# A change to a kernel

A Trainium2 kernel in raw Bass. Each change is traced through the code before it is run; then its result is given, and at the end why.

## The inputs

From the reference program:

~~~python
D_MODEL = 1024
BATCH = 1
SEQ = 1024
DEPTH = 1
D_MIX = 2 * D_MODEL
D_CONV = D_MIX // 2
D_LRU = D_MIX - D_CONV
CONV_GROUPS = 8
LRU_HEADS = 8
LRU_HEAD_DIM = D_LRU // LRU_HEADS
CONV_KERNEL = 31
SHORT_CONV = 4
LRU_C = 8.0
D_IN = 3 * D_CONV + 2 * D_LRU
EPS = 1e-6
GRID_W = 64
CTX_LEN = 256
N_MIXERS = 2
M_HEADS = 4
M_DV = D_MODEL // M_HEADS
M_DK = M_DV // 2
M_CHUNK = 128
M_PROJ = 2 * M_HEADS * M_DK + 2 * M_HEADS * M_DV + 4 * M_HEADS
F_GROUPS = 8
F_GROUP_DIM = D_MODEL // F_GROUPS
FFN_DIM = 2816
CONV_W = 3
_drawn_inputs = setup_inputs
def setup_inputs(seed=0):
    out = dict(first_inputs(seed))
    for name, value in second_inputs(seed + 1).items():
        if name != "x":
            out[name + "_2"] = value
    return out
def setup_inputs(seed=0):
    import zlib
    import numpy as np
    out = dict(_drawn_inputs(seed))
    spreads = {}
    factors = {'dw_b': 3.961,
     'cln_b': 6.651,
     'pw2_b': 3.675,
     'br': 8.0,
     'bi': 5.924,
     'ffn_conv_b_2': 7.823}
    for name, (base, spread) in spreads.items():
        noise = np.random.default_rng([zlib.crc32(name.encode()), seed]).standard_normal(out[name].shape)
        drawn = base * np.exp(spread * noise) if base else spread * noise
        out[name] = __import__('jax').numpy.asarray(drawn.astype(out[name].dtype))
    for name, factor in factors.items():
        out[name] = (out[name] * factor).astype(out[name].dtype)
    return out
~~~

## The kernel

This version passes the check below. Parts that the changes do not touch are left out, as marked.

~~~python
from contextlib import ExitStack
import concourse.bass as bass
from concourse import mybir
F32 = mybir.dt.float32
F32R = mybir.dt.float32r
ALU = mybir.AluOpType
ACT = mybir.ActivationFunctionType
ds = bass.ds
P = 128
EPS = 1e-6
BIG = 1e30
GRID = 64
def block_pair_kernel(nc, A, out):
    x, ctx = A["x"][0], A["ctx_2"][0]
    SEQ, D = x.shape
    CTX = ctx.shape[0]
    KD = D // P
# ... lines 18 to 24 left out
    ALL = CTX + SEQ
    NCH = ALL // P
    HQ = HEADS * DK
# ... lines 28 to 33 left out
    O_PAIRS = (HQ // P + KD) // 2
# ... lines 35 to 77 left out
    with ExitStack() as ctxs:
# ... lines 79 to 84 left out
        def share(total, *events):
            at_count = 0
            for name, n in events:
                shared[name] = (total, at_count)
                at_count += n
# ... lines 90 to 101 left out
        for n in range(4):
            share(f"tile_in{n}", (f"mod_in{n}", 32), (f"ada_in{n}", 16 * KD if n < 3 else 0), (f"late_in{n}", 16 * KD), (f"act_in{n}", 0))
        for s in range(2):
            share(f"cs_tile_in{s}", (f"mod_in{4 + s}", 32), (f"cs_in{s}", 0))
            share(f"res_tile_in{s}", (f"mod_in{6 + s}", 32), (f"res_in{s}", 0))
        for n, name in enumerate(("g_in", "g_high", "g_low")):
            share(f"x_in{n}_then_v_out{n}", (f"x_in{n}", 16), (name, KD * (32 if n == 0 else 1)), (f"v_out{n}", 0))
        share("x_in3_then_v_bias_in", ("x_in3", 16), ("g_used", KD), ("v_bias_in", 0))
        for a, b, n in (("xT_ps", "v_ps", NT), ("h_t", "v_sb", KD)):
            share(f"{a}_then_{b}", (a, n), (b, 0))
        share("c_in_then_lf_out", ("c_in", 16), ("lf_out", 0))
        share("pool_stage", ("msum_zero", 1), ("pads_zero", 1))
        for v in range(2):
            share(f"pair_in{v}", (f"oq_in{v}", 16 * O_PAIRS), (f"q_in{v}", 0))
        for name, n in (("hi", 7), ("lo", 7), ("used", 7)):
            share(f"pair_{name}", (f"oq_{name}", n * O_PAIRS), (f"q_{name}", 0))
        share("pair_weight_sums", ("os_ok", 4 * O_PAIRS), ("s_ok", 0))
        share("pair_bank_sums", ("osum_ok", 7 * O_PAIRS), ("sum_ok", 0))
# ... lines 120 to 127 stand in the diff
                sems[name] = sem(name)
            return sems[name]
        BEGIN_AT_ONE = ("cs_free0", "cs_free1", "res_free0", "res_free1", "msum_ok", "xs_ok",
# ... lines 131 to 133 left out
        def at(name, n):
            return ev(name), n + (1 if name in BEGIN_AT_ONE else shared.get(name, (name, 0))[1])
        with nc.sbuf_tensor("mod_tiles", [P, 2 * KD, SEQ], F32) as mod_t:
            pass
        XH = sb("XH", [P, KD, SEQ], F32R)
        XL = sb("XL", [P, KD, SEQ], F32R)
# ... lines 140 to 150 left out
        VP = SEQ + 32
        LP = SEQ + 4
        SCR = sb("SCR", [P, VP + LP + 5 * SEQ])
# ... lines 154 to 174 left out
        US = sb("US", [P, SEQ // 2])
# ... lines 176 to 182 left out
        b1 = B1[:].rearrange("p k t -> p (k t)")
# ... lines 184 to 186 left out
        EARLY, LATE = 2, 4
# ... lines 188 to 210 left out
        HALF = SEQ // 2
# ... lines 212 to 228 left out
        def part(t, h):
            return t[:, HALF * h:HALF * (h + 1)]
# ... lines 231 to 238 left out
        def tokens_of(i):
            return [(quarter(XH, 0, 0), quarter(XL, 0, 0)), (quarter(XH, 1, 0), quarter(XL, 1, 0)),
                    tuple(t[:].rearrange("p k (a t) -> p (k a t)", a=2).rearrange("p (k t) -> p k t", k=HK) for t in (XCH, XCL)),
                    (quarter(XH, 0, 1), quarter(XL, 0, 1)), (CT[:, 0], CT[:, 1]),
                    (quarter(XH, 1, 1), quarter(XL, 1, 1)), (CT[:, 2], CT[:, 3])][i]
# ... lines 244 to 254 left out
        SUMS = 7
        holes = [SCR[:, n:n + HALF] for n in (0, 1536, 3076, 4612)]
        t3_t = [b1[:, n:n + HALF] for n in (6144, 5632, 5120, 4608)]
# ... lines 258 to 265 stand in the diff
            return weights_of(i) if i < 3 else o_sum(i - 3)
        def o_bank(q):
            b = (q + (2 if q >= 7 * (O_PAIRS - 2) else 0)) % 8
            return part(PS[b // 2], b % 2)
        def o_out(i):
            return stage[i // 2][:, CTX + HALF * (i % 2):CTX + HALF * (i % 2 + 1)]
        def o_column(s):
            return HQ + 2 * P * s if s < K_PAIRS else 2 * HQ + D + 2 * P * (s - K_PAIRS)
        def bank_read(q):
            s, i = divmod(q, 7)
            return ("pair_copy", s + 1) if i == 0 else ("sum_ok", SUMS * s + (0, 1, 7, 6, 2, 4, 5)[i])
        def channel(p):
            return PAIRS + p if p < 2 else p - 2
        def pcol(name, k=0):
            return PV[:, ds(k + col[name], 1)]
# ... lines 281 to 287 stand in the diff
        for d, flat in enumerate((b1, b2)):
            m = {}
            def take(buf, off, *parts):
# ... lines 291 to 297 left out
            second_slot = (2 * ALL, HQ)[d]
            for slot, (buf, off) in enumerate(((SCR, d * n_loaded), (flat, second_slot))):
# ... lines 300 to 321 left out
        hi_done, lo_done, unit_used = sem("hi_done"), sem("lo_done"), sem("unit_used")
# ... lines 323 to 349 left out
        Q_TILES, QK_TILES = HQ // P, 2 * HQ // P
        V_PASSES = [(blocks, half) for blocks in (range(0, NCH // 2), range(NCH // 2, NCH)) for half in range(2)]
        V_STEP = KD // 4
        V_UNITS = 4 * len(V_PASSES)
        V_BLOCKS = NCH // 2
        GxG, Gx = Product(1), Product(Q_TILES + V_UNITS, tiles=Q_TILES)
# ... lines 356 to 361 left out
        v_bias = T[6]
        v_stage = [b1[:, 2 * ALL + LATE * D + HALF * n:2 * ALL + LATE * D + HALF * (n + 1)] for n in range(3)]
        def v_bank(n):
            b = (4 + n) % 8
            return part(PS[b // 2], b % 2)
# ... lines 367 to 377 left out
        PAIRS, HK = KF - 2, KD // 2
# ... lines 379 to 406 left out
            def link(self, ins):
                self.sig(ins)
                self.wait()
# ... lines 410 to 434 left out
        def _(sp):
# ... lines 436 to 472 left out
            sp.dma_start(ctxT_d.rearrange("(k p) t -> p k t", p=P),
                         SCR[:, VP:VP + 2 * SEQ].rearrange("p (k t) -> p k t", k=KD)).then_inc(ev("ctxT_out"), 16)
# ... lines 475 to 525 left out
            def proj_unit(t):
                slot = (GxG.U + t) % 2
                if t >= V_FIRST:
                    (_, half), u = V_PASSES[(t - V_FIRST) // 4], (t - V_FIRST) % 4
                    rows, c = V_STEP * P * u, 2 * HQ + HALF * half
                    sp.wait_ge(lo_done, GxG.U + t + 1)
                    sp.dma_start(v_weights(raw[slot]), m_in_w[rows:rows + V_STEP * P, c:c + HALF].rearrange("(k p) n -> p k n", p=P)).then_inc(landed[slot], 16)
# ... lines 533 to 540 left out
            def v_store(p):
                blocks, half = V_PASSES[p]
                for i, c in enumerate(blocks):
                    n = V_BLOCKS * p + i
                    sp.wait_ge(*at("v_sb", n + 1))
                    sp.dma_start(v_d[c, :, HALF * half:HALF * (half + 1)], v_stage[n % 3]).then_inc(ev(f"v_out{n % 3}"), 16)
# ... lines 547 to 551 left out
            for c in range(NC):
                sp.dma_start(qkvo_d[c, :, Q_TILES:2 * Q_TILES, :], kctx[:, :, P * c:P * (c + 1)]).then_inc(ev("kctx_out"), 16)
# ... lines 554 to 557 left out
            for k in range(0, KD, 2):
                sp.wait_ge(*at("x2_sb", k + 2))
# ... lines 560 to 569 left out
            sp.dma_start(UN[0][32:32 + HEADS, :], gates_d[2 * HEADS:3 * HEADS, :]).then_inc(ev("rows_in"), 16)
            sp.dma_start(v_bias, A["m_in_b_2"][0][2 * HQ:2 * HQ + D].rearrange("(o n) -> o n", o=1).to_broadcast([P, D])).then_inc(ev("v_bias_in"), 16)
# ... lines 572 to 580 left out
            sp.dma_start(UN[1][32:32 + HEADS, :], lf_d[HEADS:2 * HEADS, :]).then_inc(ev("rows_in"), 16)
            proj_store(4)
            proj_unit(8)
            def rows_store():
                sp.wait_ge(*at("rows_sb", 1))
                for q, (f, b) in enumerate(zip(RQ, UN)):
                    for d, r in enumerate((f[0:HEADS, :], b[32:32 + HEADS, :])):
# ... lines 588 to 590 left out
                        sp.dma_start(dst, src).then_inc(ev("rows_out"), 16)
            def late_load(n):
                if n >= 4:
                    sp.wait_ge(*at("late_summed", n - 3))
                h, k = divmod(n, KD)
                sp.dma_start(late_t[n % 4], ada_w[P * k:P * (k + 1), D * (EARLY + h):D * (EARLY + h + 1)]).then_inc(ev(f"late_in{n % 4}"), 16)
            def chunk_load(n, d, slot, outputs=True):
# ... lines 598 to 601 left out
                sp.dma_start(m["qk" if outputs else "k"], qkvo_d[c, :, 0 if outputs else Q_TILES:QK_TILES, :]).then_inc(ev(f"chunk_in{d}{slot}"), 16)
# ... lines 603 to 605 left out
            for u in range(4, V_UNITS):
                proj_unit(V_FIRST + u)
                if u in (6, 10, 14):
                    v_store((u - 6) // 4)
# ... lines 610 to 618 stand in the diff
                        sp.wait_ge(lo_done, PAIR_UNIT + 1 + v)
                    else:
                        sp.wait_ge(*at("oq_lo", 7 * s - 5 + v))
                        sp.wait_ge(*at("os_ok", 4 * s))
                    if s < O_PAIRS:
                        sp.dma_start(raw[(PAIR_UNIT + v) % 2][:], cols_of(m_in_w, 0, KD, o_column(s) + P * v)).then_inc(ev(f"oq_in{v}"), 16)
                    else:
                        half_unit(v)
            def half_unit(t):
                unit(G5.U + t, (G5.U + t) % 2, cols_of(m_out_w, 0, KD, t % KD * P))
# ... lines 629 to 634 stand in the diff
                if s == 1:
                    for n in range(3):
                        sp.wait_ge(*at(f"v_out{n}", 16 * len(range(n, NCH * 2, 3))))
                    sp.dma_start(ROWS, rows_d[0:NCOL, :]).then_inc(ev("gate_rows_in"), 16)
                if s < O_PAIRS - 2:
                    for n in range(4 + 7 * s, 4 + 7 * (s + 1)):
                        late_load(n)
                elif s == O_PAIRS - 2:
                    sp.wait_ge(*at("late_summed", LATE * KD))
# ... lines 644 to 647 left out
            sp.wait_ge(*at("oq_used", 7 * (O_PAIRS - 1) + 4))
# ... lines 649 to 676 left out
            for u in range(8):
                unit(G6.U + u, (G6.U + u) % 2, cols_of(up_w, 0, KD, FFN * (1 - u % 2) + P * channel(u % 4 // 2)))
                if u == 5:
                    for h in range(2):
                        sp.wait_ge(*at(f"x3_sb{h}", KD))
                        sp.dma_start(x3_d.rearrange("(k p) t -> p k t", p=P)[:, :, HALF * h:HALF * (h + 1)], B2[:, :, HALF * h:HALF * (h + 1)]).then_inc(ev("x3_out"), 16)
# ... lines 683 to 708 left out
            for g, (k0, kc) in enumerate(down):
# ... lines 710 to 712 left out
                else:
                    for t in range(2, KD):
                        if t == 5 and g == 0:
                            for h in range(2):
                                sp.dma_start(B2[:, :, HALF * h:HALF * (h + 1)], x3_d.rearrange("(k p) t -> p k t", p=P)[:, :, HALF * h:HALF * (h + 1)]).then_inc(ev("x3_in"), 16)
# ... lines 718 to 729 left out
            for n, c in enumerate(ORDER[NT // 2:]):
                for h in range(2):
                    sp.wait_ge(*at("fin_ok", KD + 2 * n + h + 1))
                    sp.dma_start(out[0][P * c:P * (c + 1), HALF * h:HALF * (h + 1)], part(LATE_T[n], h)).then_inc(ev(f"fin_out{n % 2}"), 16)
# ... lines 734 to 736 left out
        def _(pool):
            step = Chain(pool, "pool_step")
            tt = nc.gpsimd.tensor_tensor
            def low(U, slot, kc=KD):
                pool.wait_ge(hi_done, U + 1)
                tt(wl[slot][:, 0:kc, :], raw[slot][:, 0:kc, :], wh[slot][:, 0:kc, :].bitcast(F32), ALU.subtract).then_inc(lo_done, 1)
# ... lines 743 to 762 left out
            def side_add(j, m):
# ... lines 764 to 770 left out
                tt(s, s, side_tmp[m % 2][:, 0:SEQ - d], ALU.add).then_inc(ev("side_sum"), 1)
            def conv_sum(j):
# ... lines 773 to 775 left out
                tt(msum_t, msum_t, B1[:, ds(j, 1), :].rearrange("p a t -> p (a t)"), ALU.add).then_inc(ev("msum_ok"), 1)
            def l1_low(U):
                low(U, U % 2)
            def gates_low(i):
# ... lines 780 to 782 left out
                tt(g_wl, g_raw, g_wh.bitcast(F32), ALU.subtract).then_inc(ev("g_low"), 1)
            for j in range(KD):
# ... lines 785 to 789 left out
                tt(B1[:, j, :], vc_t, sg_t, ALU.mult).then_inc(ev("v_ok"), 1)
# ... lines 791 to 801 left out
            for i in range(KD):
# ... lines 803 to 805 left out
                if i < KD - 1:
                    pool.wait_ge(*at("xsh", i + 1))
                    tt(xsL, xs_t, xsH.bitcast(F32), ALU.subtract).then_inc(ev("xsl"), 1)
                l1_low(cs_unit(i) + 2)
                pool.wait_ge(*at("i_ok", i + 1))
                tt(i_t, i_t, xs_t, ALU.mult).then_inc(ev("ixs"), 1)
                if i < KD - 1:
                    pool.wait_ge(*at("th_ok", i + 1))
                    tt(th_t, th_t, r_t, ALU.mult).then_inc(ev("m2"), 1)
                    pool.wait_ge(*at("mult_ok", i + 1))
                    tt(i_t, th_t, i_t, ALU.mult).then_inc(ev("bx"), 1)
# ... lines 817 to 834 left out
            nc.gpsimd.memset(T[4], 0.0).then_inc(ev("ssq_ok"), 1)
            nc.gpsimd.memset(T[6], 0.0).then_inc(ev("ssq_ok"), 1)
# ... lines 837 to 870 stand in the diff
            def o_weight_sum(s, n):
                if n == 0:
# ... lines 873 to 880 left out
                x, y, op = ((a21, a22, ALU.add), (o_sum(0), a11, ALU.subtract), (a12, o_sum(1), ALU.subtract), (a11, a21, ALU.subtract))[n]
                tt(o_sum(n), x, y, op).then_inc(ev("os_ok"), 1)
            for q in range(7 * O_PAIRS):
                o_low(q)
                s, i = divmod(q, 7)
# ... lines 886 to 893 left out
            def q2(j, d, slot):
# ... lines 895 to 897 left out
                tt(M[d]["q2"], m["q"], m["U"], ALU.mult).then_inc(ev("q2_ok"), 1)
            def masked(j, d, slot):
                M_t = M[d]["slots"][slot]["M"]
                pool.wait_ge(*at(f"chunk_in{d}{slot}", 48 * ((j + NC) // 2) + 48))
                tt(M_t, M_t, mask[d][:].rearrange("p (o t) -> p o t", o=1).to_broadcast([P, HEADS, P]), ALU.add).then_inc(ev("d_ok"), 1)
            def read_norm(n):
                pool.wait_ge(*at(f"h_rec{n // 2}", 1))
                t, q = H[n].rearrange("p a (b e) -> p a b e", b=2), slice(HEADS * n, HEADS * (n + 1))
                tt(t, t, small[:, 5, q].rearrange("p (a b e) -> p a b e", a=2, e=1).to_broadcast([P, 2, 2, DV]), ALU.mult).then_inc(ev("hn_ok"), 1)
# ... lines 907 to 916 left out
            for n in range(4):
                pool.wait_ge(*at("xh_r", n + 1))
                tt(columns(XL, n), by_block(H[n]), columns(XH, n).bitcast(F32), ALU.subtract).then_inc(ev("xl_r"), 1)
            pool.wait_ge(*at("hrms", 4))
            nc.gpsimd.memset(ysum_t, 0.0).then_inc(ev("yssq_ok"), 1)
            def y_sum(t):
# ... lines 923 to 925 left out
                tt(s, s, part(ysq_t, t // KD), ALU.add).then_inc(ev("yssq_ok"), 1)
# ... lines 927 to 938 left out
            def down_low(k):
                pool.wait_ge(*at("xh_G7", k + 1))
                tt(XL[:, k, :], act_tile(k), XH[:, k, :].bitcast(F32), ALU.subtract).then_inc(ev("xl_G7"), 1)
            def q_low(q):
                pool.wait_ge(*at("q_hi", q + 1))
                tt(ring(wl, q), weights_of(q % 7), ring(wh, q).bitcast(F32), ALU.subtract).then_inc(ev("q_lo"), 1)
            def weight_sum(s, n):
# ... lines 946 to 955 left out
                tt(sum_of(n), x, y, op).then_inc(ev("s_ok"), 1)
            pool.wait_ge(*at("xl_G6", KD))
            for k in range(HK):
                pool.wait_ge(*at("h2_t1", k + 1))
                tt(tok(k, 0), tok(k, 1), tok(k, 0), ALU.subtract).then_inc(ev("t1_add"), 1)
            first_low(6)
            first_low(7)
            for k in range(HK):
                pool.wait_ge(*at("t23_add", 2 * k + 2))
                tt(tok(k + HK, 0), tok(k + HK, 0), tok(k + HK, 1), ALU.subtract).then_inc(ev("t4_add"), 1)
# ... lines 966 to 980 left out
            for g in range(len(down)):
# ... lines 982 to 984 left out
                else:
                    nc.gpsimd.memset(T[0], 0.0).then_inc(ev("zssq_ok"), 1)
                    low(G7[g].U + 1, (G7[g].U + 1) % 2, LAST_KC)
                    for t in range(2 * KD - 1):
# ... lines 989 to 993 left out
                        tt(s, s, part(T[3], t // KD), ALU.add).then_inc(ev("zssq_ok"), 1)
        @block.scalar
        def _(act):
            step = Chain(act, "act_step")
            f = nc.scalar.activation
            def high(U, slot, kc=KD):
                act.wait_ge(landed[slot], U // 2 * 16 + 16)
                act.wait_ge(unit_used, U + 1)
                f(wh[slot][:, 0:kc, :], raw[slot][:, 0:kc, :], ACT.Copy).then_inc(hi_done, 1)
            def high_at(base, i, kc=KD):
                act.wait_ge(landed[base % 2], 16 * i + 16 * (base // 2 + 1))
                act.wait_ge(unit_used, 2 * i + (base + 1))
# ... lines 1006 to 1133 left out
            def lru_high(k):
# ... lines 1135 to 1138 left out
                else:
                    act.wait_ge(unit_used, L1.end)
                f(XH[:, k, :], lru_out[k], ACT.Copy).then_inc(ev("xh_G1"), 1)
# ... lines 1142 to 1184 left out
            def g1_evac(t):
                b = (G1.T + t) % 2
                act.wait_ge(unit_used, G1.U + t + 3)
# ... lines 1188 to 1194 left out
            def x_used(before, release, k, kc=KD):
                if k < kc - 1:
                    act.wait_ge(*at(release, k + 1))
                else:
                    act.wait_ge(unit_used, before.end)
# ... lines 1200 to 1207 left out
            for k in range(KD):
# ... lines 1209 to 1215 left out
                f(XH[:, k, :], T[2 + k % 2], ACT.Copy).then_inc(ev("xh_G2"), 1)
            tiles(G2, None)
            for k in range(KD):
# ... lines 1219 to 1222 left out
                f(XH[:, k, :], B1[:, k, :], ACT.Copy).then_inc(ev("xh_G3"), 1)
# ... lines 1224 to 1239 left out
            for t in range(CX.n):
                b = (CX.T + t) % 2
                act.wait_ge(unit_used, CX.U + t + 3)
                f(kctx[:, t, :], PS[b][:, 0:CTX], ACT.Identity, bias=pcol("m_in_b", Q_TILES + t)).then_inc(ev("kctx_sb"), 1)
# ... lines 1244 to 1253 left out
            for k in range(KD):
                act.wait_ge(*at("x2n", k + 1))
                f(XH[:, k, :], T[4 + k % 2], ACT.Identity, bias=ADA[:, k, 0:1]).then_inc(ev("xh_Gx"), 1)
            def proj(e, bias, ctx=False):
                s = e % 2
                b = (PAIR + s) % 2
                act.wait_ge(unit_used, e + (GxG.U + 3))
# ... lines 1261 to 1271 left out
            high_at(GxG.U + 2, 0)
            proj(0, pcol("gate_b"), True)
            for t in range(1, Q_TILES + 1):
                if t >= 2:
                    high_at(GxG.U + t + 1, 0)
# ... lines 1277 to 1279 left out
                    step.link(f(LS[:, 1, :], LS[:, 0, :], ACT.Abs))
                    f(LS[:, 1, :], LS[:, 1, :], ACT.Exp, scale=-1.0).then_inc(ev("f_e"), 1)
            def token_high(m):
# ... lines 1283 to 1292 stand in the diff
            def o_high(q):
                s, i = divmod(q, 7)
                if i < 3:
# ... lines 1296 to 1298 left out
                if q < 4:
                    act.wait_ge(unit_used, PAIR_UNIT + 1 + q // 2)
# ... lines 1301 to 1303 left out
            def o_copy(s):
                act.wait_ge(*at("oq_used", 7 * s + 1))
                if s:
                    act.wait_ge(*at("osum_ok", SUMS * s))
                f(US[:], o_bank(7 * s), ACT.Copy).then_inc(ev("opair_copy"), 1)
            def o_finish(s, v):
                act.wait_ge(*at("osum_ok", SUMS * s + (4, 7)[v]))
                row = stage[v][:, CTX:ALL]
                if s < K_PAIRS:
                    c = Q_TILES + 2 * s + v
# ... lines 1314 to 1318 left out
                    step.link(f(row, row, ACT.Copy, scale=pcol("m_norm_g_2", t)))
                act.dma_start(qkvo_d[NC:NCH, :, c, :].rearrange("c p t -> p c t"), row.rearrange("p (c t) -> p c t", t=P)).then_inc(ev(f"proj_out{v}"), 16)
# ... lines 1321 to 1327 stand in the diff
                o_copy(s)
                if s:
# ... lines 1330 to 1332 left out
                if s < O_PAIRS - 1:
# ... lines 1334 to 1341 left out
            o_finish(O_PAIRS - 1, 0)
            o_finish(O_PAIRS - 1, 1)
            act.wait_ge(*at("oq_used", 7 * O_PAIRS))
# ... lines 1345 to 1378 left out
            def read_high(n):
# ... lines 1380 to 1382 left out
                f(columns(XH, n), by_block(H[n]), ACT.Copy).then_inc(ev("xh_r"), 1)
# ... lines 1384 to 1396 left out
            def y_evac(t):
                high_at(G5.U + 2 + t, 0)
                b, h = (G5.T + t) % 2, t // KD
                act.wait_ge(unit_used, G5.U + t + 3)
# ... lines 1401 to 1417 left out
            def h2_high(h, k):
                act.wait_ge(*at(f"h2_t{h}", k + 1))
                if k == 0:
                    act.wait_ge(unit_used, G5.U + KD * (h + 1) + 2)
                f(part(XH[:, k, :], h), part(B1[:, k, :], h), ACT.Identity, bias=ADA[:, 3 * KD + k, 0:1]).then_inc(ev("xh_G6"), 1)
# ... lines 1423 to 1464 left out
            def q_high(q):
# ... lines 1466 to 1470 left out
                if q < 4:
                    act.wait_ge(unit_used, G6.U + 9 + q // 2)
# ... lines 1473 to 1618 left out
        def _(pe):
# ... lines 1620 to 1783 left out
            def late_chunk_opening(g, ready):
                for s, k0, k1 in ((0, 0, KD - 1), (1, 0, KD - 3), (0, KD - 1, KD), (1, KD - 3, KD)):
# ... lines 1786 to 1794 left out
                    if k1 == KD:
                        last.then_inc(unit_used, 1)
# ... lines 1797 to 1841 left out
            def v_block(n, c, U, u):
                if u == 0:
                    if n >= 8:
                        pe.wait_ge(*at("v_sb", n - 7))
# ... lines 1846 to 1849 left out
            def v_pass(p, blocks):
                for u in range(4):
# ... lines 1852 to 1854 left out
                    for kk in range(V_STEP):
                        k = V_STEP * u + kk
                        for i, c in enumerate(blocks):
# ... lines 1858 to 1862 left out
                            if k == KD - 1 and i < V_BLOCKS - 1:
                                last.then_inc(ev("v_ps"), 1)
                    last.then_inc(unit_used, 1)
# ... lines 1866 to 1871 left out
            def o_product(s, i):
# ... lines 1873 to 1877 left out
                if not earlier:
                    pe.wait_ge(*at("v_sb", q + 13))
                else:
                    before, n = divmod(earlier[-1], 7)
                    if n == 0:
                        pe.wait_ge(*at("opair_copy", before + 1))
                    else:
                        pe.wait_ge(*at("osum_ok", SUMS * before + (0, 1, 7, 6, 2, 4, 5)[n]))
                if q == 7 * (O_PAIRS - 1):
                    pe.wait_ge(*at("late_used", 1))
                if s == 0 and i == 2:
                    pe.wait_ge(*at("tk_lo", 3 * HK))
                elif s == 0 and i == 6:
                    pe.wait_ge(*at("t3_lo", HK))
# ... lines 1892 to 1898 stand in the diff
            for s in range(O_PAIRS):
# ... lines 1900 to 1906 stand in the diff
                for i in range(7):
                    o_product(s, i)
            def scores(k, slot, d, seq):
# ... lines 1910 to 1912 left out
                if x == 0:
                    pe.wait_ge(*at("cols_sb", 1))
                    pe.wait_ge(*at("osum_ok", SUMS * (O_PAIRS - 1) + 4))
# ... lines 1916 to 1921 left out
                if seq:
                    if y:
                        pe.wait_ge(*at("p_ok", y))
                    else:
                        pe.wait_ge(*at("osum_ok", SUMS * O_PAIRS))
# ... lines 1927 to 1929 left out
            def heads(k, slot, d, seq):
# ... lines 1931 to 1938 left out
                def update(h):
# ... lines 1940 to 1942 left out
                    if x == 0 and h == 0:
                        pe.wait_ge(*at("osum_ok", SUMS * (O_PAIRS - 1) + 5))
# ... lines 1945 to 1988 left out
            def half_tile(g, t, ps, h, between={}):
# ... lines 1990 to 1994 left out
                last.then_inc(unit_used, 1)
            def skewed_opening(g, t, pss, h, ready, between={}, ahead=3):
                for n in range(KD + ahead):
                    if n in between:
                        between[n]()
                    for s, k in ((0, n), (1, n - ahead)):
                        if 0 <= k < KD:
# ... lines 2002 to 2006 left out
                            if k == KD - 1:
                                last.then_inc(unit_used, 1)
# ... lines 2009 to 2024 left out
            for c in range(2):
                pe.wait_ge(*at("xl_r", 2 * c + 2))
                for s in range(2):
# ... lines 2028 to 2032 left out
                    if c == 1:
                        last.then_inc(unit_used, 1)
# ... lines 2035 to 2172 left out
        def _(dve):
# ... lines 2174 to 2390 left out
            for k in range(KD):
                V.tensor_tensor(B1[:, k, :], B1[:, k, :], PS[2][:], ALU.subtract).then_inc(ev("ln_sub"), 1)
# ... lines 2393 to 2401 left out
            def ln_low(k):
                dve.wait_ge(*at("xh_G2", k + 1))
                V.tensor_tensor(XL[:, k, :], T[2 + k % 2], XH[:, k, :].bitcast(F32), ALU.subtract).then_inc(ev("xl_G2"), 1)
# ... lines 2405 to 2409 left out
            def tiles(g, evac, n=None, first=0, end=None):
                end = end or g.n // 2
                def pair(i):
                    for s in range(2):
                        b = (g.T + s) % 2
                        dve.wait_ge(unit_used, 2 * i + (g.U + s + 3))
# ... lines 2416 to 2436 left out
            def g2_last(s):
                b = (G2.T + s) % 2
                dve.wait_ge(unit_used, G2.U + KD + s + 1)
                g2(KD - 2 + s, s, KD // 2 - 1, PS[b], taken[b])
            def g3_low(first, end):
                for k in range(first, end):
                    dve.wait_ge(*at("xh_G3", k + 1))
                    V.tensor_tensor(XL[:, k, :], B1[:, k, :], XH[:, k, :].bitcast(F32), ALU.subtract).then_inc(ev("xl_G3"), 1)
# ... lines 2445 to 2464 left out
            for k in range(KD):
# ... lines 2466 to 2468 left out
                V.tensor_tensor(XCL[:, k, :], tmp, XCH[:, k, :].bitcast(F32), ALU.subtract).then_inc(ev("xl_c"), 1)
                dve.wait_ge(*at("xl_c", k + 1))
            tiles(G3, x1_sums, 1, 1, KD // 2 - 1)
            for s in range(2):
                b = (G3.T + s) % 2
                dve.wait_ge(unit_used, G3.U + KD + s + 1)
# ... lines 2475 to 2486 left out
            def x_low(k):
                dve.wait_ge(*at("xh_Gx", k + 1))
                stt(out=XL[:, k, :], in0=T[4 + k % 2], scalar=ADA[:, k, 0:1], in1=XH[:, k, :].bitcast(F32), op0=ALU.add, op1=ALU.subtract).then_inc(ev("xl_Gx"), 1)
            for k in range(KD):
                if k >= 2:
                    dve.wait_ge(*at("xl_Gx", k - 1))
# ... lines 2493 to 2498 left out
                    V.tensor_copy(T[0], PS[2][:]).then_inc(ev("n1_copy"), 1)
            x_low(KD - 1)
# ... lines 2501 to 2506 stand in the diff
            stt(out=LS[:, 0, :], in0=LS[:, 0, :], scalar=0.0, in1=LS[:, 4, :], op0=ALU.min, op1=ALU.subtract).then_inc(ev("lf_sb"), 1)
            def reverse(dst, src):
                for a, b in ((0, CTX), (CTX, ALL)):
# ... lines 2510 to 2514 left out
            reverse(RI, UN[0])
            reverse(RF, UN[1])
            step.link(V.tensor_tensor_scan(out=RB, data0=RZ, data1=RF, initial=0.0, op0=ALU.mult, op1=ALU.add))
            step.link(V.tensor_tensor(RI, RI, RB, ALU.subtract))
# ... lines 2519 to 2521 left out
            step.link(V.tensor_copy(by_chunk(RZ)[:, 1:NCH, 0], by_chunk(RB)[:, 0:NCH - 1, P - 1]))
            step.link(V.tensor_tensor_scan(out=RM, data0=RZ, data1=RI, initial=0.0, op0=ALU.add, op1=ALU.max))
# ... lines 2524 to 2529 stand in the diff
                for n in range(first, end):
                    h, k = divmod(n, KD)
# ... lines 2532 to 2593 stand in the diff
                step.link(V.tensor_tensor(ADA[:, ready:6 * KD, 0], LATE_PS, pvec("ada_b_2", 6 * KD)[:, ready:6 * KD], ALU.add))
                dve.wait_ge(*at("cols_sb", 1))
                dve.sem_inc(ev("late_used"), 1)
# ... lines 2597 to 2602 left out
                    for m in M[d]["slots"]:
                        step.link(V.memset(m["va"][:, :, DV:VW], 1.0))
                dve.sem_inc(ev("rec_zero"), 1)
# ... lines 2606 to 2617 stand in the diff
            dve.wait_ge(*at("ecol", 1))
            step.link(V.tensor_scalar(ECOL[:, :, 0:2 * HEADS], ECOL[:, :, 0:2 * HEADS], float(DK) ** 0.5, None, ALU.mult))
            def weigh(k, slot, d, seq):
# ... lines 2621 to 2625 left out
                if x == 0:
                    for h in range(5, SUMS):
                        bank_sum_pair(O_PAIRS - 1, h)
# ... lines 2629 to 2685 left out
            def read_low(n):
                dve.wait_ge(*at("xh_r", n + 1))
                dve.wait_ge(*at("xl_r", n))
                V.tensor_tensor(columns(XL, n), by_block(H[n]), columns(XH, n).bitcast(F32), ALU.subtract).then_inc(ev("xl_r"), 1)
# ... lines 2690 to 2706 left out
            def half_norms(h):
# ... lines 2708 to 2716 left out
                def h2_low(k):
                    dve.wait_ge(*at("xh_G6", KD * h + k + 1))
                    stt(out=part(XL[:, k, :], h), in0=part(B1[:, k, :], h), scalar=ADA[:, 3 * KD + k, 0:1], in1=part(XH[:, k, :], h).bitcast(F32),
                        op0=ALU.add, op1=ALU.subtract).then_inc(ev("xl_G6"), 1)
                for k in range(KD):
                    stt(out=part(B1[:, k, :], h), in0=part(B2[:, k, :], h), scalar=SC[:, 7, k:k + 1], in1=PS[3][:, HALF:SEQ], op0=ALU.mult, op1=ALU.mult).then_inc(ev(f"h2_t{h}"), 1)
# ... lines 2723 to 2725 left out
            V.tensor_tensor(BD[:], ADA[:, 3 * KD + HK:4 * KD, 0], ADA[:, 3 * KD:3 * KD + HK, 0], ALU.subtract).then_inc(ev("bd_ok"), 1)
# ... lines 2727 to 2733 left out
            def tok_low(i, k):
                dve.wait_ge(*at("xt_hi", k + 1 + HK * {4: 0, 6: 1, 2: 2, 3: 3}[i]))
                H_t, L_t = tokens_of(i)
                high = H_t[:, k, :].bitcast(F32)
# ... lines 2738 to 2757 left out
            def first_act(p):
                b = 3 if p else (G6.T + 1) % 2
                dve.wait_ge(unit_used, 2 * p + (G6.U + 8))
# ... lines 2761 to 2792 left out
                V.tensor_tensor(tok(k, 1), tok(k + HK, 1), tok(k, 1), ALU.subtract).then_inc(ev("t23_add"), 1)
                V.tensor_tensor(tok(k + HK, 1), tok(k + HK, 1), tok(k, 0), ALU.subtract).then_inc(ev("t23_add"), 1)
# ... lines 2795 to 2882 left out
~~~

## The check

Each version is built for the chip and then run in the instruction-level simulator with its race detector on. The run must end, and the outputs must be finite and agree with the reference within bounds. A version can fail by a data race, a semaphore race, a deadlock, NaN or inf, wrong values, a read of memory that it has not written, or a refusal by the build. The simulator fills memory that was never written with NaN and refuses most reads of bytes that still belong to an earlier tile.

## Change 1, to the kernel above

~~~diff
--- before.py
+++ after.py
@@ -120,8 +120,7 @@
         share("pair_first_copy", ("opair_copy", O_PAIRS), ("pair_copy", 0))
         share("pair_token_high", ("tk_hi", 3 * KD // 2), ("t3_hi", KD // 2), ("xt_hi", 0))
         share("pair_token_low", ("tk_lo", 3 * KD // 2), ("xt_lo", 0))
-        share("pair_token_sums", ("tk_sum", 3 * KD // 2), ("t3_lo", KD // 2), ("t23_add", 0))
-        share("pair_token_first", ("t3_sum", 3 * KD // 2), ("t1_add", 0))
+        share("pair_token_sums", ("tk_sum", 3 * KD // 2), ("t3_sum", KD // 2), ("t3_lo", KD // 2), ("t23_add", 0))
         def ev(name):
             name = shared.get(name, (name, 0))[0]
             if name not in sems:
@@ -258,8 +257,10 @@
         def o_tokens(i):
             return [(quarter(XH, 0, 0), quarter(XL, 0, 0)), (quarter(XH, 1, 0), quarter(XL, 1, 0)), tokens_of(2),
                     (CT[:, 0], CT[:, 1]), (CT[:, 2], CT[:, 3]), (quarter(XH, 1, 1), quarter(XL, 1, 1)), (quarter(XH, 0, 1), quarter(XL, 0, 1))][i]
+        full_t = [SCR[:, n:n + HALF] for n in (512, 1024, 1536, 2048, 2560, 3076, 3588, 4100)]
         def block_sum(m):
-            return divmod(m, 3)[1], divmod(m, 3)[0], holes[m % 4]
+            i, k = ((0, 1)[m % 2], m // 2) if m < 2 * HK else (2, m - 2 * HK)
+            return i, k, full_t[2 * k + i % 2]
         def o_sum(i):
             return holes[i].rearrange("p (k n) -> p k n", n=P)
         def o_weights(i):
@@ -281,7 +282,7 @@
         def pvec(name, n):
             return PV[:, col[name]:col[name] + n]
         RF, RI, RB, RM, RZ, RO = (b2[0:36, ALL * n:ALL * (n + 1)] for n in range(6))
-        UN = [b1[0:36, ALL * n:ALL * (n + 1)] for n in range(2, 4)] + [SCR[0:36, VP + LP + SEQ + ALL * n:VP + LP + SEQ + ALL * (n + 1)] for n in range(2)] + [RB]
+        UN = [b1[0:36, ALL * n:ALL * (n + 1)] for n in range(2, 5)] + [SCR[0:36, 4612:4612 + ALL], RB]
         stage = [b1[:, ALL * n:ALL * (n + 1)] for n in range(2)]
         RQ = [RI, RF, RO, RZ, RM]
         M = []
@@ -610,9 +611,6 @@
                 if u == 7:
                     rows_store()
                     sp.wait_ge(*at("rows_out", 16 * 10))
-                if u == V_UNITS - 1:
-                    for n in range(4):
-                        late_load(n)
             def pair_load(s):
                 for v in range(2):
                     if s == 0:
@@ -629,6 +627,9 @@
             def gate_load(n):
                 sp.dma_start(by_block(H_GATE[n]), qkvo_d[NC + ORDER[n], :, GATE_ROW // P - KD:GATE_ROW // P, :].rearrange("p (a b) t -> p a b t", a=2)).then_inc(ev(f"o_in{n % 4}"), 16)
             pair_load(0)
+            sp.wait_ge(*at("tk_lo", 3 * HK))
+            for n in range(4):
+                late_load(n)
             v_store(3)
             for s in range(O_PAIRS):
                 pair_load(s + 1)
@@ -837,34 +838,8 @@
             low_tiles(G3)
             low_tiles(CX)
             low_tiles(GxG)
-            def t3_sum(n):
-                k, i = divmod(n, 3)
-                if i == 0:
-                    tt(t3_t[k], XH[:, k + HK, HALF:SEQ].bitcast(F32), XH[:, k, HALF:SEQ].bitcast(F32), ALU.subtract).then_inc(ev("t3_sum"), 1)
-                elif i == 1:
-                    if k:
-                        pool.wait_ge(*at("t3_sum", n - 1))
-                    tt(US[:], XL[:, k + HK, HALF:SEQ].bitcast(F32), XL[:, k, HALF:SEQ].bitcast(F32), ALU.subtract).then_inc(ev("t3_sum"), 1)
-                else:
-                    pool.wait_ge(*at("t3_sum", n))
-                    tt(t3_t[k], t3_t[k], US[:], ALU.add).then_inc(ev("t3_sum"), 1)
-            def token_low(m):
-                i, k, full = block_sum(m)
-                pool.wait_ge(*at("tk_hi", m + 1))
-                high, low_t = (x[:, k, :] for x in o_tokens((3, 4, 2)[i]))
-                tt(low_t, full, high.bitcast(F32), ALU.subtract).then_inc(ev("tk_lo"), 1)
-            T3_AT = {0: (0, 2), 1: (2, 4), 2: (4, 6), 3: (6, 8), 4: (8, 9), 14: (9, 12)}
-            LOW_AT = {7: (0, 2), 9: (2, 4), 10: (4, 6), 11: (6, 8), 12: (8, 10), 13: (10, 12)}
             for u in range(1 - Q_TILES, V_UNITS):
                 low(GxG.U + V_FIRST + u, (GxG.U + V_FIRST + u) % 2)
-                if u == 0:
-                    pool.wait_ge(*at("xl_Gx", KD))
-                elif u == 14:
-                    pool.wait_ge(*at("rows_out", 16 * 10))
-                for n in range(*T3_AT.get(u, (0, 0))):
-                    t3_sum(n)
-                for m in range(*LOW_AT.get(u, (0, 0))):
-                    token_low(m)
             def o_low(q):
                 pool.wait_ge(*at("oq_hi", q + 1))
                 tt(ring(wl, q), o_weights(q % 7), ring(wh, q).bitcast(F32), ALU.subtract).then_inc(ev("oq_lo"), 1)
@@ -1283,10 +1258,10 @@
                 i, k, full = block_sum(m)
                 act.wait_ge(*at("tk_sum", m + 1))
                 f(o_tokens((3, 4, 2)[i])[0][:, k, :], full, ACT.Copy).then_inc(ev("tk_hi"), 1)
-            HIGH_AT = {7: (0, 2), 9: (2, 6), 10: (6, 9), 11: (9, 12)}
+            HIGH_AT = {8: (0, 8), 9: (8, 9), 10: (9, 11), 11: (11, 12)}
             for u in range(1, V_UNITS):
                 high_at(GxG.U + V_FIRST + u, 0)
-                if u == 7:
+                if u == 8:
                     act.wait_ge(*at("rows_out", 16 * 10))
                 for m in range(*HIGH_AT.get(u, (0, 0))):
                     token_high(m)
@@ -1321,7 +1296,7 @@
             for q in range(4):
                 o_high(q)
             for k in range(HK):
-                act.wait_ge(*at("t3_sum", 3 * k + 3))
+                act.wait_ge(*at("t3_sum", k + 1))
                 f(XH[:, k, HALF:SEQ], t3_t[k], ACT.Copy).then_inc(ev("t3_hi"), 1)
             for s in range(O_PAIRS):
                 o_high(7 * s + 4)
@@ -1892,7 +1867,9 @@
                 for k in range(HK):
                     for n, (W, Y) in enumerate(((W_H, X_H), (W_L, X_H), (W_H, X_L))):
                         ins = mm(bank, W[:, k, :], Y[:, k, :], start=(k == 0 and n == 0), stop=(k == HK - 1 and n == 2))
-                        c = 12 * (i - 1) + 3 * k + n
+                        c = 12 * (i - 3) + 3 * k + n
+                        if s == O_PAIRS - 2 and c == 0:
+                            pe.wait_ge(*at("late_summed", LATE * KD))
                         if s == O_PAIRS - 2 and 0 <= c < LATE * KD:
                             late_column(c)
                 ins.then_inc(ev("oq_used"), 1)
@@ -1900,7 +1877,6 @@
                 if s == O_PAIRS - 2:
                     pe.wait_ge(*at("gate_rows_in", 16))
                     pe.wait_ge(*at("opair_copy", s))
-                    pe.wait_ge(*at("late_summed", LATE * KD))
                     for c in range(NCH):
                         last = nc.tensor.transpose(COLS_BANK[:, NCOL * c:NCOL * (c + 1)], ROWS[:, P * c:P * (c + 1)], ident[0:NCOL, 0:NCOL])
                     last.then_inc(ev("cols_ps"), 1)
@@ -2501,6 +2477,47 @@
             dve.wait_ge(*at("n1_copy", 1))
             for k in range(KD):
                 stt(out=B2[:, k, :], in0=B2[:, k, :], scalar=pcol("final_g", k), in1=T[0], op0=ALU.mult, op1=ALU.mult).then_inc(ev("x2_sb"), 1)
+            def v_evac(p):
+                half = V_PASSES[p][1]
+                for n in range(V_BLOCKS * p, V_BLOCKS * (p + 1)):
+                    i = n - V_BLOCKS * p
+                    if i < V_BLOCKS - 1:
+                        dve.wait_ge(*at("v_ps", (V_BLOCKS - 1) * p + i + 1))
+                    else:
+                        dve.wait_ge(unit_used, GxG.U + Q_TILES + 4 * (p + 1) + 3)
+                    if n >= 3:
+                        dve.wait_ge(*at(f"v_out{n % 3}", 16 * (n // 3)))
+                    V.tensor_tensor(v_stage[n % 3], v_bank(n), part(v_bias, half), ALU.add).then_inc(ev("v_sb"), 1)
+            def halves_of(c, h):
+                return XH[:, c, h:h + HALF].bitcast(F32), XL[:, c, h:h + HALF].bitcast(F32)
+            def token_sum(m):
+                i, k, full = block_sum(m)
+                x12, x11, x22, x21 = (halves_of(c, h) for c, h in ((k, HALF), (k, 0), (k + HK, HALF), (k + HK, 0)))
+                if i == 0:
+                    step.link(V.tensor_tensor(full, x12[0], x11[0], ALU.subtract))
+                    step.link(V.tensor_tensor(full, full, x12[1], ALU.add))
+                    V.tensor_tensor(full, full, x11[1], ALU.subtract).then_inc(ev("tk_sum"), 1)
+                    return
+                x = x22 if i == 1 else x21
+                if i == 1:
+                    dve.wait_ge(*at("tk_sum", m))
+                else:
+                    dve.wait_ge(*at("tk_lo", 2 * k + 1))
+                step.link(V.tensor_tensor(full, x[0], full_t[2 * k + 1 - i % 2], ALU.subtract))
+                V.tensor_tensor(full, full, x[1], ALU.add).then_inc(ev("tk_sum"), 1)
+            def token_low(m):
+                i, k, full = block_sum(m)
+                dve.wait_ge(*at("tk_hi", m + 1))
+                high, low_t = (x[:, k, :] for x in o_tokens((3, 4, 2)[i]))
+                V.tensor_tensor(low_t, full, high.bitcast(F32), ALU.subtract).then_inc(ev("tk_lo"), 1)
+            def t3_sum(k):
+                x22, x12 = halves_of(k + HK, HALF), halves_of(k, HALF)
+                step.link(V.tensor_tensor(t3_t[k], x22[0], x12[0], ALU.subtract))
+                step.link(V.tensor_tensor(t3_t[k], t3_t[k], x22[1], ALU.add))
+                V.tensor_tensor(t3_t[k], t3_t[k], x12[1], ALU.subtract).then_inc(ev("t3_sum"), 1)
+            dve.wait_ge(*at("x2_sb", KD))
+            for m in range(2 * HK):
+                token_sum(m)
             dve.wait_ge(*at("f_in", 32))
             dve.wait_ge(*at("f_e", 1))
             log1p(LS[:, 1, :], LS[:, 2, :], LS[:, 3, :], LS[:, 4, :])
@@ -2524,6 +2541,8 @@
             step.link(V.memset(mprev[:], 0.0))
             step.link(V.tensor_tensor(mprev[:, 1:NCH], by_chunk(RB)[:, 0:NCH - 1, P - 1], by_chunk(RM)[:, 0:NCH - 1, P - 1], ALU.add))
             step.link(V.scalar_tensor_tensor(out=RF, in0=RB, scalar=-1.0, in1=RM, op0=ALU.mult, op1=ALU.subtract))
+            dve.wait_ge(*at("v_bias_in", 16))
+            v_evac(0)
             step.link(V.tensor_tensor(by_chunk(RO), by_chunk(RI), by_chunk(RM)[:, :, P - 1:P].to_broadcast([36, NCH, P]), ALU.subtract))
             step.link(V.tensor_tensor(by_chunk(RZ), bc(mprev[:], P), by_chunk(RM), ALU.subtract))
             def late_sums(first, end):
@@ -2532,62 +2551,43 @@
                     dve.wait_ge(*at(f"late_in{n % 4}", 16 * (n // 4 + 1)))
                     add_product(late_acc[:, D * h:D * (h + 1)], late_t[n % 4], k, 0).then_inc(ev("late_summed"), 1)
                     dve.wait_ge(*at("late_summed", n + 1))
-            def v_evac(p):
-                half = V_PASSES[p][1]
-                for n in range(V_BLOCKS * p, V_BLOCKS * (p + 1)):
-                    i = n - V_BLOCKS * p
-                    if i < V_BLOCKS - 1:
-                        dve.wait_ge(*at("v_ps", (V_BLOCKS - 1) * p + i + 1))
-                    else:
-                        dve.wait_ge(unit_used, GxG.U + Q_TILES + 4 * (p + 1) + 3)
-                    if n >= 3:
-                        dve.wait_ge(*at(f"v_out{n % 3}", 16 * (n // 3)))
-                    V.tensor_tensor(v_stage[n % 3], v_bank(n), part(v_bias, half), ALU.add).then_inc(ev("v_sb"), 1)
-            def token_sum(m):
-                i, k, full = block_sum(m)
-                if m >= 4:
-                    dve.wait_ge(*at("tk_lo", m - 3))
-                x12, x11, x22, x21 = ((XH[:, c, h:h + HALF].bitcast(F32), XL[:, c, h:h + HALF].bitcast(F32))
-                                      for c, h in ((k, HALF), (k, 0), (k + HK, HALF), (k + HK, 0)))
-                if i == 0:
-                    step.link(V.tensor_tensor(full, x12[0], x11[0], ALU.subtract))
-                    step.link(V.tensor_tensor(full, full, x12[1], ALU.add))
-                    V.tensor_tensor(full, full, x11[1], ALU.subtract).then_inc(ev("tk_sum"), 1)
-                else:
-                    x = x22 if i == 1 else x21
-                    dve.wait_ge(*at("tk_sum", m))
-                    step.link(V.tensor_tensor(full, x[0], holes[(m - 1) % 4], ALU.subtract))
-                    V.tensor_tensor(full, full, x[1], ALU.add).then_inc(ev("tk_sum"), 1)
             def bank_sum_pair(s, n):
                 i = (1, 4, 3, 5, 6, 3, 2)[n]
                 dve.wait_ge(*at("oq_used", 7 * s + max(i, (1, 4, 4, 5, 6, 6, 6)[n]) + 1))
                 if n == 0:
                     dve.wait_ge(*at("opair_copy", s + 1))
                     dve.wait_ge(*at("proj_out0", 16 * (DIRECT[0] + s)))
+                else:
+                    dve.wait_ge(*at("osum_ok", SUMS * s + (0, 1, 2, 3, 3, 5, 5)[n]))
+                if n == 5:
                     dve.wait_ge(*at("proj_out1", 16 * (DIRECT[1] + s)))
-                else:
-                    dve.wait_ge(*at("osum_ok", SUMS * s + (0, 1, 2, 3, 3, 5, 5)[n]))
                 g0, g1, v0, v1, u = o_out(0), o_out(1), o_out(2), o_out(3), US[:]
                 dst, src = ((g0, u), (u, u), (g1, u), (g1, g1), (u, u), (v1, u), (v0, u))[n]
                 V.tensor_tensor(dst, o_bank(7 * s + i), src, ALU.add).then_inc(ev("osum_ok"), 1)
             def t3_low(k):
                 dve.wait_ge(*at("t3_hi", k + 1))
                 V.tensor_tensor(XL[:, k, HALF:SEQ], t3_t[k], XH[:, k, HALF:SEQ].bitcast(F32), ALU.subtract).then_inc(ev("t3_lo"), 1)
-            dve.wait_ge(*at("v_bias_in", 16))
-            v_evac(0)
             for q in range(5):
                 reverse(UN[q], RQ[q])
             dve.sem_inc(ev("rows_sb"), 1)
-            for m in range(6):
-                if m == 2:
-                    dve.wait_ge(*at("rows_out", 16 * 10))
+            dve.wait_ge(*at("rows_out", 16 * 10))
+            for m in range(2 * HK):
+                token_low(m)
+            token_sum(2 * HK)
+            token_sum(2 * HK + 1)
+            v_evac(1)
+            token_low(2 * HK)
+            token_low(2 * HK + 1)
+            for m in range(2 * HK + 2, 3 * HK):
                 token_sum(m)
-            v_evac(1)
-            for m in range(6, 3 * HK):
-                token_sum(m)
+                token_low(m)
+            for k in range(HK):
+                t3_sum(k)
             v_evac(2)
             late_sums(0, 4)
             v_evac(3)
+            for k in range(HK):
+                t3_low(k)
             def last_rows():
                 dve.wait_ge(*at("late_ps", 1))
                 V.tensor_copy(COLS, COLS_BANK[:, 0:NCH * NCOL].rearrange("p (c n) -> p c n", n=NCOL)).then_inc(ev("cols_sb"), 1)
@@ -2606,12 +2606,9 @@
             for s in range(O_PAIRS):
                 for n in range(SUMS if s < O_PAIRS - 1 else 5):
                     bank_sum_pair(s, n)
-                    if s == 0 and n < 2:
-                        t3_low(2 * n)
-                        t3_low(2 * n + 1)
                     if s < O_PAIRS - 2:
                         late_sums(4 + 7 * s + n, 5 + 7 * s + n)
-                    elif s == O_PAIRS - 2 and n == 3:
+                    elif s == O_PAIRS - 2 and n == 5:
                         last_rows()
                     elif s == O_PAIRS - 1 and n == 1:
                         zero_state()
~~~

### Trace

1. The hunks in order:
   - `share`: `t3_sum` moves into `pair_token_sums`, and `t1_add` becomes its own name.
   - `full_t` adds eight 512-wide SCR tiles, and `block_sum` is reordered.
   - `UN[2]` moves to b1 and `UN[3]` to SCR 4612.
   - SP: the four first `late_load`s move behind `pair_load(0)` and a `tk_lo` wait.
   - Pool loses `t3_sum` and `token_low` with its `xl_Gx` and `rows_out` waits.
   - ACT: `HIGH_AT` and the `t3_sum` wait change.
   - PE: late columns shift to i=3..5, and the `late_summed` wait moves.
   - DVE gains the token work early, `v_evac(0)` moves earlier, and `t3_low` comes before the pair loop.
   - The `proj_out1` wait moves to n=5, and `last_rows` moves to n=5.

2. Constants: SEQ=1024, KD=8, HK=4, ALL=1280, HALF=512, V_UNITS=16, O_PAIRS=6, V_BLOCKS=5. SCR has 1056+1028+5120=7204 columns.

3. Semaphore bases. `pair_token_sums` now has tk_sum at 0, t3_sum at 12, t3_lo at 16 and t23_add at 20. Tk_sum gets 12 increments (m=0..11), t3_sum 4 and t3_lo 4. All come from DVE in that program order, and t23_add is also DVE. ACT waits `at("t3_sum", k+1)` = 13..16, which only t3_sum increments can reach. tk_lo now has only DVE increments, as has xt_lo. `t1_add` is a Pool event alone with base 0. One name is dropped and one added, so the semaphore count is unchanged.

4. Does `full_t` overlap itself or its neighbours? The offsets give 512..3072 in five tiles and 3076..4612 in three, all disjoint. `UN[3]` begins at 4612 and ends at 5892. `v_bias = T[6]` has a hidden definition. The printed lines show no overlap.

5. Block sums by hand.
   - m=0: i=0, k=0, tile 0.
   - m=1: i=1, k=0, tile 1, reading `full_t[2k+1-1]` = tile 0 after tk_sum 1.
   - m=7: i=1, k=3, tile 7, reading tile 6.
   - m=8: i=2, k=0, tile 0, reading tile 1. It overwrites S1 after tk_lo 2k+1 = 1, which is the low of m=0.
   - m=11: k=3, tile 6, after tk_lo 7 (m=6).

   The algebra is as before: x22-S1, then x21-S2. t3 is x22-x12 in high and low parts, the same value.

6. Are the inputs of the early sums written? XH comes from ACT, and `x_low` waits for `xh_Gx`. XL and the T[0] reads are earlier DVE work, and `dve.wait_ge(*at("x2_sb", KD))` follows them. Older SCR users such as ctxT_out have hidden waits, so no failure can be shown from them.

7. UN. b1 5120..6400 lies below `v_stage` (6656). `reverse(UN[2])` writes it, and `t3_t` (4608..6656) and `late_acc` are written only after DVE waits rows_out 160. The list still has five entries ending in RB.

8. Is CT or XCH overwritten too soon? ACT at u=8 waits rows_out, then does m=0..7, which touch only CT. m=8 (XCH) comes at u=9 after `high_at`, which waits for unit 7 used. Context chunks belong to passes 0 and 1 (units 0..7), so XCH is free. DVE lows wait for each tk_hi, so they inherit this.

9. Could the long chain deadlock?
   - DVE does `v_evac(0)`: n=3 needs v_out0 16 from `v_store(0)` at SP u=6, which needs unit 2 used. Then rows_sb lets SP u=7 go on.
   - token_low(0..7) needs ACT u=8, which needs unit 6 used. Pass 1 needs v_sb only up to 2.
   - token_sum(8), (9), then `v_evac(1)`: n=8 needs v_out2 32 from `v_store(1)` at u=10. proj_unit(10) needs the low of unit 8, which is available.
   - token_low(9) needs tk_hi 10, from ACT u=10, which waits for unit 8 used. Unit 8 needs v_sb 7, given by `v_evac(1)` just done.
   - ACT m=10 waits tk_sum 11, which DVE gives after token_low(9). m=11 waits for unit 9 used, which needs nothing further from DVE.
   - SP's wait for tk_lo 12 sits after `pair_load(0)`, which needs the lows of units 14 and 15. These need unit 13 used, and so v_sb 12 from `v_evac(2)`. late_sums(0,4) comes after that.
   - `v_evac(3)` at n=18 needs v_out0 96 from `v_store(3)`, issued after the late loads.

   No cycle appears.

10. Pool lost its own ordering with the hole tiles. `o_sum(1)` is SCR 1536..2048 = full_t[2], and `o_sum(2)` is full_t[5]. Could Pool write them while DVE or ACT reads? Pool's low of unit 14 needs hi 14, which needs unit 12 used and so v_sb 12. DVE issues that after token_low(11), and the Trainium skill's tensor engine page states VectorE is strict FIFO. ACT's last token high precedes its high of unit 12. rows_out arrives by the same path, covering hole 3 against `UN[3]`. Closed.

11. `t3_low` before the pair loop waits t3_hi. ACT issues that after o_high(0..3), before `o_copy(0)`, so no bank sum is needed. o_high(3) waits PAIR_UNIT+2, unit 15 used, so the V passes have finished with XH's second half. US is no longer touched by t3.

12. Late columns: c=12(i-3)+3k+n gives 0..11, 12..23 and 24..35, so all 32 columns are covered by i=5. The bank shift makes q=28..34 use banks 6,7,0,1,2,3,4 and q=35 bank 5. The only late_used wait is at q=35, and opair_copy 4 frees bank 5 (q=21). This matches late columns living in bank 5. `last_rows` after n=5 waits late_ps. PE reaches q=34 without late_used, so no cycle. The PSUM page's collision rule is met because DVE reads bank 5 only after late_ps, before q=35.

13. PE reads late_acc later. A chunk load into b1 2560 could collide, but those SP lines are left out. The printed wait for oq_used 39 lies beyond i=5 of s=4.

14. Bank sums: stage[1] is first written at n=5 (v1), then n=6 (v0). The proj_out1 wait sits at n=5, and for s=5 the same function runs in `weigh`. Closed.

15. All moved operations are SBUF float32 elementwise on VectorE, which is legal. The riskiest new access is Pool's hole write over `full_t`, closed by v_sb 12 through PE and ACT. What remains is hidden early users of SCR. The forecast is a pass.

Verdict before the run: it passes the check (chance of passing: 77 in 100).

### Result

The version passed the check.

## Why change 1 passed

A near version failed with a data race:

~~~text
RaceCondition: Single-core race (core 0)
WRITE(SCR) without proper synchronization with prior op READ(SCR) which is DVE instruction #540, but this WRITE is only synchronized with DVE instructions through #530.
Prior Instruction I-16038 : DVE TensorScalarPtr out=[dt.float32@B2_set+7168:[[8192, 128], [1, 1024]]] in=[dt.float32@B2_set+7168:[[8192, 128], [1, 1024]], dt.float32@PV_set+319:[[768, 128], [1, 1]], dt.float32@SCR_set:[[7204, 128], [1, 1024]]] op0=AluOpType.mult reverse0=False op1=AluOpType.mult reverse1=False apply_transpose=False is_tensor_scalar_addr=False is_scalar_tensor_tensor=True is_tensor_tensor_scan=False negate_second_output=False  update:S[dve_rows]++1
[cut]
~~~

From that version to this one:

~~~diff
--- before.py
+++ after.py
@@ -2516,4 +2516,5 @@
                 step.link(V.tensor_tensor(t3_t[k], t3_t[k], x22[1], ALU.add))
                 V.tensor_tensor(t3_t[k], t3_t[k], x12[1], ALU.subtract).then_inc(ev("t3_sum"), 1)
+            dve.wait_ge(*at("x2_sb", KD))
             for m in range(2 * HK):
                 token_sum(m)
~~~

The easiest place to break is the first early `token_sum`. `full_t` starts at SCR column 512, so `full_t[0]` is columns 512 to 1023. Just before it, the eight `x2_sb` instructions read `T[0]`. The near version's message prints that operand as `SCR_set` with `[1, 1024]`, columns 0 to 1023. The prior read writes `B2_set+7168`, which is k=7, the last of the loop.

Without `dve.wait_ge(*at("x2_sb", KD))`, the SCR write was ordered with DVE only through #530, while the read was #540. The message cuts off the write. It is likely the first subtraction of `token_sum(0)` into `full_t[0]`, since the missing line stood directly before that loop. The added line waits for all KD=8 increments, so all eight reads have completed before any `full_t` write.

The rule that VectorE queue order alone does not order a write after an earlier read comes from the message. The Bass notes add that same-engine waits are often required. The DVE page measures only read-after-write without a semaphore.

The later reuses are ordered too. `token_sum(8)` waits for `tk_lo` 1 before overwriting `full_t[0]`. Pool's hole writes come behind the DVE and ACT work through `v_sb` 12 and the unit waits, partly by left-out lines.

On a chip. No chip run of this version is shown, and a pass in the simulator leaves that open.

The trace in hindsight. The forecast was right. Step 6 holds the deciding fact: the "T[0] reads are earlier DVE work" and the wait follows them. It never says that `full_t[0]` lies inside `T[0]`.

Step 4 is incomplete rather than false. Its "the printed lines show no overlap" is about `v_bias`, and the printed code leaves out where `T` starts. It does not ask about `T[0]`, whose read the message puts at SCR 0 to 1023, which contains 512 to 1023.

Step 15 is false twice. "All moved operations are SBUF float32" omits `v_evac`, whose `v_bank` operand is PSUM. "The riskiest new access is Pool's hole write" misses the `T[0]` overwrite that the near version raced on.

Steps 8 to 13 rest partly on left-out lines, such as `V_FIRST`, `late_column` and the chunk loads. The pass settles their doubts for the simulator.

To carry over. When scratch tiles are moved to an earlier point on the same engine, list the last reads of every older view of those columns and find the wait or explicit drain that covers the final one on each engine before the first new write.
